# A change to a kernel

A Trainium2 kernel in raw Bass. Each change is traced through the code before it is run; then its result is given, and at the end why.

## The inputs

From the reference program:

~~~python
D_MODEL = 1024
BATCH = 1
SEQ = 512
DEPTH = 1
HEAD_DIM = 64
LRU_WIDTH = D_MODEL // 2
LRU_BLOCKS = 8
LRU_BLOCK_DIM = LRU_WIDTH // LRU_BLOCKS
CONV_WIDTH = 4
LRU_C = 8.0
NSA_HEADS = D_MODEL // 128
NSA_KV_HEADS = 2
NSA_GROUP = NSA_HEADS // NSA_KV_HEADS
NSA_WIDTH = NSA_HEADS * HEAD_DIM
NSA_KV_WIDTH = NSA_KV_HEADS * HEAD_DIM
CMP_LEN = 32
CMP_STRIDE = 16
SLC_LEN = 64
N_SELECT = 16
WINDOW = 512
SLC_Q_CHUNK = 32
FOX_HEADS = D_MODEL // 128
FOX_WIDTH = FOX_HEADS * HEAD_DIM
Q_BLOCK = 128
D_MIX = LRU_WIDTH + NSA_WIDTH + FOX_WIDTH
IN_SPLITS = (LRU_WIDTH, LRU_WIDTH,
             NSA_WIDTH, NSA_KV_WIDTH, NSA_KV_WIDTH, NSA_KV_WIDTH, NSA_KV_WIDTH, NSA_KV_WIDTH, NSA_KV_WIDTH,
             3 * NSA_HEADS, NSA_WIDTH,
             FOX_WIDTH, FOX_WIDTH, FOX_WIDTH, FOX_HEADS, FOX_WIDTH)
D_IN = sum(IN_SPLITS)
IN_OFFSETS = tuple(int(o) for o in np.cumsum(IN_SPLITS)[:-1])
NORM_EPS = 1e-6
NEG_INF = -1e30
FORCE_SCORE = 1e9
def setup_inputs(seed: int = 0) -> dict:
    key = jax.random.key(seed)
    ks = jax.random.split(key, 22)
    f32 = jnp.float32
    def nrm(k, shape, scale):
        return jax.random.normal(k, shape, f32) * scale
    L = DEPTH
    a0 = jax.random.uniform(ks[10], (L, LRU_WIDTH), f32, 0.9, 0.999)
    return {
        'x': nrm(ks[0], (BATCH, SEQ, D_MODEL), 1.0),
        'norm_g': 1.0 + nrm(ks[1], (L, D_MODEL), 0.1),
        'w_in': nrm(ks[2], (L, D_MODEL, D_IN), D_MODEL ** -0.5),
        'w_out': nrm(ks[3], (L, D_MIX, D_MODEL), D_MIX ** -0.5),
        'conv_w': nrm(ks[4], (L, CONV_WIDTH, LRU_WIDTH), CONV_WIDTH ** -0.5),
        'conv_b': nrm(ks[5], (L, LRU_WIDTH), 0.02),
        'lru_wa': nrm(ks[6], (L, LRU_BLOCKS, LRU_BLOCK_DIM, LRU_BLOCK_DIM), LRU_BLOCK_DIM ** -0.5),
        'lru_ba': nrm(ks[7], (L, LRU_WIDTH), 0.1),
        'lru_wx': nrm(ks[8], (L, LRU_BLOCKS, LRU_BLOCK_DIM, LRU_BLOCK_DIM), LRU_BLOCK_DIM ** -0.5),
        'lru_bx': nrm(ks[9], (L, LRU_WIDTH), 0.1),
        'lru_lambda': jnp.log(a0) - jnp.log1p(-a0),
        'nsa_q_g': 1.0 + nrm(ks[11], (L, HEAD_DIM), 0.1),
        'nsa_k_g': 1.0 + nrm(ks[12], (L, 3, HEAD_DIM), 0.1),
        'cmp_pe_k': nrm(ks[13], (L, CMP_LEN, HEAD_DIM), 0.1),
        'cmp_pe_v': nrm(ks[14], (L, CMP_LEN, HEAD_DIM), 0.1),
        'cmp_wk': nrm(ks[15], (L, CMP_LEN, HEAD_DIM, HEAD_DIM), (CMP_LEN * HEAD_DIM) ** -0.5),
        'cmp_wv': nrm(ks[16], (L, CMP_LEN, HEAD_DIM, HEAD_DIM), (CMP_LEN * HEAD_DIM) ** -0.5),
        'nsa_gate_b': nrm(ks[17], (L, 3 * NSA_HEADS), 0.1),
        'fox_q_g': 1.0 + nrm(ks[18], (L, HEAD_DIM), 0.1),
        'fox_k_g': 1.0 + nrm(ks[19], (L, HEAD_DIM), 0.1),
        'fox_f_b': 2.0 + nrm(ks[20], (L, FOX_HEADS), 0.5),
    }
def setup_inputs(seed=0):
    import zlib
    import numpy as np
    out = dict(_drawn_inputs(seed))
    spreads = {}
    factors = {'conv_b': 3.551,
     'lru_ba': 8.0,
     'lru_bx': 8.0,
     'nsa_q_g': 8.0,
     'nsa_k_g': 8.0,
     'cmp_pe_k': 8.0,
     'cmp_pe_v': 3.499,
     'nsa_gate_b': 8.0,
     'fox_q_g': 5.491,
     'fox_k_g': 5.369}
    for name, (base, spread) in spreads.items():
        noise = np.random.default_rng([zlib.crc32(name.encode()), seed]).standard_normal(out[name].shape)
        drawn = base * np.exp(spread * noise) if base else spread * noise
        out[name] = jnp.asarray(drawn.astype(out[name].dtype))
    for name, factor in factors.items():
        out[name] = (out[name] * factor).astype(out[name].dtype)
    return out
~~~

## The kernel

This version passes the check below. Parts that the changes do not touch are left out, as marked.

~~~python
from contextlib import ExitStack
import numpy as np
import concourse.bass as bass
from concourse import mybir
F32 = mybir.dt.float32
F32R = mybir.dt.float32r
BF16 = mybir.dt.bfloat16
ACT = mybir.ActivationFunctionType
ALU = mybir.AluOpType
AX = mybir.AxisListType
P = 128
SEQ, D = 512, 1024
HD = 64
KT = D // P
NT = SEQ // P
LRU_T = 512 // P
HEADS = 8
KVH = 2
GROUP = HEADS // KVH
CMP_LEN, CMP_STRIDE = 32, 16
N_CMP = (SEQ - CMP_LEN) // CMP_STRIDE + 1
CMP_PAD = 32
CONV = 4
D_MIX = 1536
ET = D_MIX // P
EPS = 1e-6
NEG = -1e30
CHUNKS = ([("u", j) for j in range(4)] + [("kc", 0), ("vc", 0), ("ks", 0), ("kw", 0)]
# ... lines 29 to 31 left out
N_IN = len(CHUNKS)
N_STREAM = N_IN + ET
AT = {x: c for c, x in enumerate(CHUNKS)}
NORMED = [c for c, (kind, _) in enumerate(CHUNKS) if kind in ("ks", "kw", "nq", "fq", "fk")]
TOKEN_MAJOR = {"vn": 3, "vf": 2}
FG_W = HEADS + 3 * HEADS
VN_W = 2 * KVH * HD + FG_W
VN_P = VN_W // TOKEN_MAJOR["vn"]
NSA_END = AT["zl", 3] + 1
FOX_END = AT["zn", 3] + 1
RAW, HL = 3, 4
AHEAD = 3
T_LAG, V_LAG = 5, 7
VISITS = {0: (0,), 3: tuple(range(1, NT))}
TILES = (1, 2, 0, 0, 3, 1, 2, 3)
S_RING, P_RING, M_RING, R_RING = 4, 6, 8, 4
KEYS = 3 * P
PT_W = (NT - 1) * KEYS + NT * P
MIDDLE = 3
COLS = {"u": 0, "zl": 512, "nq": 1024, "kc": 1536, "vc": 1664, "ks": 1792, "vs": 1920, "kw": 2048, "vw": 2176,
        "gl": 2304, "zn": 2328, "fq": 2840, "fk": 3352, "vf": 3864, "fl": 4376, "zf": 4384}
CH = {}
# ... lines 54 to 59 left out
CH_W = _at
IDENT, BLOCK, CAUSAL, CMPMASK, CONST_W = 0, P, 2 * P, 3 * P, 3 * P + NT * CMP_PAD
FIRST_Z = AT["zn", 0]
TAIL_AT = (AT["kc", 0], AT["kc", 0], AT["vc", 0], AT["vc", 0], AT["ks", 0], AT["kw", 0], AT["vf", 2], AT["vf", 2])
OUT_ORDER = (2, 1, 0, 3)
STACK_LAG = 6
POOL_SQUARES = (1, 3, 5)
VECTOR_SQUARES = tuple(k for k in range(KT) if k not in POOL_SQUARES)
GAIN = {"ks": "ks_g", "kw": "kw_g", "nq": "nq_g", "fq": "fq_g", "fk": "fk_g"}
def program(nc, xT, x_tok, w_in, w_out, chan, const, lru_w, cmp_w, out):
    ctx = ExitStack()
    with ctx:
        def sem(name):
            return ctx.enter_context(nc.semaphore(name))
        def sb(name, shape, dt=F32, where=ctx):
            return where.enter_context(nc.sbuf_tensor(name, shape, dt))
# ... lines 76 to 80 left out
        ident, block_mean = (cst[:, o:o + P] for o in (IDENT, BLOCK))
# ... lines 82 to 91 left out
        qr = sb("qr", [P, 2, SEQ])
        sq = sb("sq", [P, SEQ])
        std = sb("std", [P, SEQ])
        work = sb("work", [P, SEQ])
# ... lines 96 to 142 left out
                    probs = sb("probs", [P, P_RING - 2, SEQ], F32, w)
                    pT = sb("pT", [P, 2, 2, PT_W], F32, w)
            with ExitStack() as m:
                q_fox = sb("q_fox", [P, HEADS, SEQ], F32R, m)
                kh_fox = sb("kh_fox", [P, HEADS, SEQ], F32R, m)
                kl_fox = sb("kl_fox", [P, HEADS, SEQ], F32R, m)
            with ExitStack() as m:
                yh = sb("yh", [P, ET, SEQ], F32R, m)
                yl = sb("yl", [P, ET, SEQ], F32R, m)
        with ExitStack() as v:
            x_res = sb("x_res", [P, NT, D], F32, v)
            y_out = sb("y_out", [P, NT, D], F32, v)
        bank = [ctx.enter_context(nc.psum_tensor(f"bank{i}", [P, SEQ], F32)) for i in range(8)]
        PROJ = (bank[6], bank[0], bank[1])
        AUX_A, AUX_B, MEAN = bank[2], bank[3], bank[4]
        NORM_W = bank[5]
        SCORE = (bank[4], bank[5], bank[6], bank[0])
        PT = (bank[7], bank[1])
        PTB = len(PT)
        OUT = (bank[2], bank[3])
        x_loaded = [sem(f"x_loaded{k}") for k in range(KT)]
        const_loaded, chan_loaded = sem("const_loaded"), sem("chan_loaded")
        lru_w_loaded, cmp_w_loaded = sem("lru_w_loaded"), sem("cmp_w_loaded")
        raw_loaded = [sem(f"raw_loaded{i}") for i in range(RAW)]
        wh_ready, wl_ready, w_used = sem("wh_ready"), sem("wl_ready"), sem("w_used")
        xh_ready, xl_ready, x_sq = sem("xh_ready"), sem("xl_ready"), sem("x_sq")
        x_sq_pool, x_sq_used = sem("x_sq_pool"), sem("x_sq_used")
        std_ready = sem("std_ready")
        rstd_ready, rstd_T, rcol_ready = sem("rstd_ready"), sem("rstd_T"), sem("rcol_ready")
        small_consts = sem("small_consts")
        proj_done, proj_read = sem("proj_done"), sem("proj_read")
        pad_ready = sem("pad_ready")
        conv_first, conv_done = sem("conv_first"), sem("conv_done")
        lru_gates, lru_sig, lru_tau = sem("lru_gates"), sem("lru_sig"), sem("lru_tau")
        lam_act, csp_ready = sem("lam_act"), sem("csp_ready")
        zl_sig, zl_done, sel_ready = sem("zl_sig"), sem("zl_done"), sem("sel_ready")
        ones_ready = sem("ones_ready")
        lru_sqrt, lru_seed = sem("lru_sqrt"), sem("lru_seed")
        lru_ix, lru_ixs, lru_h, lru_out = sem("lru_ix"), sem("lru_ixs"), sem("lru_h"), sem("lru_out")
        fg_sum, fg_act, gates_ready = sem("fg_sum"), sem("fg_act"), sem("gates_ready")
        log_ready, log_T, log_placed, c_ready = sem("log_ready"), sem("log_T"), sem("log_placed"), sem("c_ready")
        kv_shifted = [sem("kv_shifted_k"), sem("kv_shifted_v")]
        pe_placed, cmp_prod, cmp_moved = sem("pe_placed"), sem("cmp_prod"), sem("cmp_moved")
        cmp_evac, cmp_sq, cmp_mean, cmp_std = sem("cmp_evac"), sem("cmp_sq"), sem("cmp_mean"), sem("cmp_std")
        k_cmp_n, k_cmp_hr, k_cmp_ready = sem("k_cmp_n"), sem("k_cmp_hr"), sem("k_cmp_ready")
        v_cmp_T, v_cmp_ready = sem("v_cmp_T"), sem("v_cmp_ready")
        sq_ready, norm_mean, norm_seed = sem("sq_ready"), sem("norm_mean"), sem("norm_seed")
        normed, h_ready, l_ready, stacked = sem("normed"), sem("h_ready"), sem("l_ready"), sem("stacked")
        cmp_s, cmp_shift, cmp_exp, cmp_p = sem("cmp_s"), sem("cmp_shift"), sem("cmp_exp"), sem("cmp_p")
        cmp_pT, cmp_pT_sb, cmp_o, cmp_o_read = sem("cmp_pT"), sem("cmp_pT_sb"), sem("cmp_o"), sem("cmp_o_read")
        s_ready, max_ready, p_ready = sem("s_ready"), sem("max_ready"), sem("p_ready")
        rcp_ready, p_scaled = sem("rcp_ready"), sem("p_scaled")
        pT_ready, pT_dve, pT_act = sem("pT_ready"), sem("pT_dve"), sem("pT_act")
        av_done, pair_done = sem("av_done"), sem("pair_done")
        z_sig, y_ready = sem("z_sig"), sem("y_ready")
        yh_ready, yl_ready = sem("yh_ready"), sem("yl_ready")
        out_sum, out_ready, res_loaded, stored = sem("out_sum"), sem("out_ready"), sem("res_loaded"), sem("stored")
        def chain(eng, name):
            s, n = sem(name), [0]
            def link(ins):
                n[0] += 1
                ins.then_inc(s, 1)
                eng().wait_ge(s, n[0])
            return link
        def proj_units(c):
            return sum(1 if k not in TOKEN_MAJOR else NT if j % TOKEN_MAJOR[k] == 0 else 0 for k, j in CHUNKS[:c])
        def width(c):
            return KT * VN_P if c < N_IN and CHUNKS[c][0] == "vn" else D
        def proj_bank(unit):
            first = max(proj_units(c) for c in (0, NSA_END, FOX_END) if proj_units(c) <= unit)
            return PROJ[(unit - first) % len(PROJ)]
        def wait_bank(eng, unit):
            if unit >= len(PROJ):
                eng.wait_ge(proj_read, unit - len(PROJ) + 1)
        def nth_normed(c):
            return NORMED.index(c)
        def stack_copies(c):
            return sum(0 if CHUNKS[x][0] in ("nq", "fq") else 4 for x in NORMED[:c])
        def pool_square(k):
            return (sq, work, std)[POOL_SQUARES.index(k)][:, :]
        def half_of(s):
            return slice(s * HD, (s + 1) * HD)
        def key_planes(c, s):
            kind, j = CHUNKS[c]
            if kind == "fk":
                return kh_fox[:, 2 * j + s, :], kl_fox[:, 2 * j + s, :]
            k = s + (KVH if kind == "kw" else 0)
            return kh_nsa[:, k, :], kl_nsa[:, k, :]
        def operand_parts(c, s):
            kind, j = CHUNKS[c]
            own, other = half_of(s), half_of(1 - s)
            if kind in ("nq", "fq"):
                q = (q_nsa if kind == "nq" else q_fox)[:, 2 * j + s, :]
                return q[own, :], q[other, :]
            return tuple(plane[own, :] for plane in key_planes(c, s))
        def wait_slot(eng, c):
            k = c - HL
            if k >= N_IN:
                eng.wait_ge(w_used, k - N_IN + 1)
            elif k >= 0:
                eng.wait_ge(proj_done, proj_units(k + 1))
        pairs = [("nsa", i, b) for i in range(HEADS // 2) for b in (1, 2)] + [("fox", i, 0) for i in range(HEADS // 2)]
        PAIR_UNITS = 2 * NT
        NSA_UNITS, UNITS = HEADS * PAIR_UNITS, len(pairs) * PAIR_UNITS
        def unit(u):
            w, r = divmod(u, PAIR_UNITS)
            group, i, b = pairs[w]
            return group, 2 * i + r % 2, b, TILES[r]
        def scores_of(u):
            group, h, b, _ = unit(u)
            if group == "nsa":
                k = 2 * (b - 1) + h // GROUP
                return q_nsa[:, h, :], kh_nsa[:, k, :], kl_nsa[:, k, :]
            return q_fox[:, h, :], kh_fox[:, h, :], kl_fox[:, h, :]
        def values_of(w, side):
            group, i, b = pairs[w]
            h = 2 * i + side
            if group == "nsa":
                k = 2 * (b - 1) + h // GROUP
                return v_nsa[:, :, k * HD:(k + 1) * HD]
            return v_fox[:, :, h * HD:(h + 1) * HD]
        def out_of(w):
            group, i, _ = pairs[w]
            return i + (HEADS // 2 if group == "fox" else 0)
        def by_token(ap):
            return ap.rearrange("p (t q) -> p t q", t=NT)
        def older_outputs(i):
            return (2 * (i - 4), 2 * (i - 4) + 1)
        def split_outputs(e):
            order = [x for i in range(4, 8) for x in older_outputs(i) + ((LRU_T + i - 1,) if i > 4 else ())]
            return (order + [LRU_T + 7]).index(e) + 1
        def z_raw(i):
            return qr[:, i % 2, :] if i < 4 else probs[:, i - 4, :]
        def z_gated(i):
            return sq[:, :] if i < 4 else pT[:, (i - 4) // 2, i % 2, 0:SEQ]
        def output_tile(e):
            if e < LRU_T:
                return lambda y: y[:, e, :], y_lru[:, e, :]
            i = e - LRU_T
            return lambda y: y[:, e, :], o_nsa[:, i, :]
        def copied_by_act(u):
            return unit(u)[3] >= NT - 2
        def wait_pT(eng, u):
            if copied_by_act(u):
                eng.wait_ge(pT_act, sum(copied_by_act(x) for x in range(u + 1)))
            else:
                eng.wait_ge(pT_dve, sum(not copied_by_act(x) for x in range(u + 1)))
        def wait_pT_buffer(eng, u):
            w = u // PAIR_UNITS
            if w >= 2:
                eng.wait_ge(av_done, NT * (w - 1))
        def probs_of(u, a, b):
            slot = u % P_RING
            spare = {P_RING - 2: work, P_RING - 1: std}
            return spare[slot][:, a:b] if slot in spare else probs[:, slot, a:b]
        def pT_of(u):
            t = unit(u)[3]
            return pT[:, u // PAIR_UNITS % 2, u % 2, t * KEYS:t * KEYS + (t + 1) * P]
        def steps(first, last):
            return [(s, (lambda u: u if first <= u < last else None)) for s in range(first, last + V_LAG + PAIR_UNITS)]
        def values_step(first, last, s):
            w, r = divmod(s - V_LAG - PAIR_UNITS, PAIR_UNITS)
            return (w, VISITS[r]) if r in VISITS and first <= w * PAIR_UNITS < last else None
        def half_windows(i):
            return (AUX_A if i == 0 else AUX_B)[:, 0:(KVH + 1) * CMP_PAD].rearrange("p (g n) -> p g n", g=KVH + 1)
        block = ctx.enter_context(nc.Block())
        @block.sync
        def _(sp):
            def load_w(c):
                if c >= N_STREAM:
                    return
                if c >= RAW:
                    sp.wait_ge(wl_ready, c - RAW + 1)
                src = (w_in[c] if c < N_IN else w_out[c - N_IN])[:, 0:width(c)]
                sp.dma_start(raw[:, c % RAW, 0:width(c)], src).then_inc(raw_loaded[c % RAW], 16)
            def stack(c):
                n = nth_normed(c)
                sp.wait_ge(h_ready, 2 * n + 2)
                sp.wait_ge(l_ready, n + 1)
                for s in range(2):
                    own, other = half_of(s), half_of(1 - s)
                    for plane in key_planes(c, s):
                        sp.dma_start(plane[other, :].bitcast(F32), plane[own, :].bitcast(F32)).then_inc(stacked, 16)
            def pair_up(i):
                sp.wait_ge(proj_read, proj_units(AT["kc" if i == 0 else "vc", 0]) + 1)
                for g in range(KVH):
                    half = slice(g * HD, (g + 1) * HD)
                    sp.dma_start(kv_pair[0:HD, i, g, :], kv_cm[half, i, :]).then_inc(kv_shifted[i], 16)
                    sp.dma_start(kv_pair[HD:P, i, g, 0:SEQ - 1], kv_cm[half, i, 1:SEQ]).then_inc(kv_shifted[i], 16)
            for k in range(KT):
                sp.dma_start(x_raw[:, k, :], xT[:, k, :]).then_inc(x_loaded[k], 16)
                if k == 0:
                    sp.dma_start(chn[:, :], chan).then_inc(chan_loaded, 16)
                if k == KT // 2 - 1:
                    load_w(0)
            load_w(1)
            load_w(2)
            sp.dma_start(cst[:, :], const).then_inc(const_loaded, 16)
            sp.dma_start(cmp_w_sb[:, :, :, :], cmp_w).then_inc(cmp_w_loaded, 16)
            load_w(3)
            sp.wait_ge(xl_ready, KT)
            sp.wait_ge(x_sq, len(VECTOR_SQUARES))
            sp.wait_ge(x_sq_pool, len(POOL_SQUARES))
            sp.dma_start(lru_w_sb[:, :, :, :], lru_w).then_inc(lru_w_loaded, 16)
            for c in range(4, N_STREAM + 6):
                load_w(c)
                k = c - 5
                if 0 <= k < N_IN:
                    if CHUNKS[k][0] in ("kc", "vc"):
                        pair_up(0 if CHUNKS[k][0] == "kc" else 1)
                k = c - STACK_LAG
                if 0 <= k < N_IN and CHUNKS[k][0] in ("ks", "kw", "fk"):
                    stack(k)
                if c == N_IN + 4:
                    sp.wait_ge(proj_done, proj_units(N_IN))
                    sp.dma_start(x_res[:, :, :], x_tok).then_inc(res_loaded, 16)
            for n, t in enumerate(OUT_ORDER):
                for half in range(2):
                    cols = slice(half * 512, (half + 1) * 512)
                    sp.wait_ge(out_ready, 2 * n + half + 1)
                    sp.dma_start(out[t * P:(t + 1) * P, cols], y_out[:, t, cols]).then_inc(stored, 16)
            sp.wait_ge(stored, 16 * 2 * NT)
        @block.gpsimd
        def _(pool):
            nc.gpsimd.memset(ones, 1.0).then_inc(ones_ready, 1)
            nc.gpsimd.memset(eps1[:, :], EPS)
            nc.gpsimd.memset(half_eps[:, 0:1], -0.5 * EPS)
            nc.gpsimd.memset(half_eps[:, 1:2], -32 * EPS)
            nc.gpsimd.memset(eps64[:, :], 64 * EPS)
            nc.gpsimd.memset(one1[:, :], 1.0)
            nc.gpsimd.memset(c_parts[:, :], 0.0)
            nc.gpsimd.memset(k_cmp[:, :, :], 0.0)
            nc.gpsimd.memset(mask_row[:, 0:SEQ - P], 0.0)
            nc.gpsimd.memset(v_cmp[:, :, :], 0.0)
            nc.gpsimd.memset(v_blocks[:, :, :], 0.0).then_inc(small_consts, 1)
            for k in POOL_SQUARES:
                pool.wait_ge(x_loaded[k], 16)
                nc.gpsimd.tensor_tensor(pool_square(k), x_raw[:, k, :], x_raw[:, k, :], ALU.mult).then_inc(x_sq_pool, 1)
            nc.gpsimd.memset(kv_pair[:, :, KVH, :], 0.0).then_inc(pe_placed, 1)
            pool.wait_ge(pe_placed, 1)
            pool.wait_ge(chan_loaded, 16)
            for i, name in enumerate(("pe_k", "pe_v")):
                nc.gpsimd.tensor_copy(kv_pair[:, i, KVH, 0:CMP_LEN:2],
                                      chn[:, CH[name]:CH[name] + CMP_LEN // 2]).then_inc(pe_placed, 1)
            pool.wait_ge(xl_ready, KT)
            pool.wait_ge(x_sq, len(VECTOR_SQUARES))
            for j in range(LRU_T):
                nc.gpsimd.memset(u_pad[j][:, 0:CONV - 1], 0.0).then_inc(pad_ready, 1)
            def scale_probs(first, last):
                for u in range(first, last):
                    group, h, b, t = unit(u)
                    q, n = u // 2, (t + 1) * P
                    pool.wait_ge(rcp_ready, q + 1)
                    p = probs_of(u, 0, n)
                    gate = gates[:, t, HEADS + 3 * h + b:HEADS + 3 * h + b + 1] if group == "nsa" else one1[:, :]
                    nc.gpsimd.tensor_scalar(p, p, rcp[:, q % R_RING, u % 2:u % 2 + 1], gate,
                                            ALU.mult, ALU.mult).then_inc(p_scaled, 1)
            pool.wait_ge(small_consts, 1)
            def gate_input(j):
                pool.wait_ge(lru_sig, 2 * j + 2)
                nc.gpsimd.tensor_tensor(ig[j][:, :], ig[j][:, :], xc[j][:, :], ALU.mult).then_inc(lru_ix, 1)
            def scale_input(j):
                pool.wait_ge(lru_sqrt, j + 1)
                pool.wait_ge(lru_ix, j + 1)
                nc.gpsimd.tensor_tensor(ig[j][:, :], ig[j][:, :], u_pad[j][:, 0:SEQ], ALU.mult).then_inc(lru_ixs, 1)
            for j in range(LRU_T - 1):
                gate_input(j)
            for j in range(LRU_T - 1):
                scale_input(j)
            gate_input(LRU_T - 1)
            pool.wait_ge(gates_ready, 1)
            scale_probs(0, NSA_UNITS)
            scale_input(LRU_T - 1)
            scale_probs(NSA_UNITS, UNITS)
        @block.scalar
        def _(act):
            link = chain(lambda: act, "act_chain")
            def split_ahead(c):
                if c + AHEAD != AT["vn", 2]:
                    split(c + AHEAD)
            def split(c):
                if c >= N_STREAM:
                    return
                act.wait_ge(raw_loaded[c % RAW], 16 * (c // RAW + 1))
                wait_slot(act, c)
                act.activation(wh[:, c % HL, 0:width(c)], raw[:, c % RAW, 0:width(c)], ACT.Copy).then_inc(wh_ready, 1)
            def ch(name, j=0):
                return chn[:, CH[name] + j:CH[name] + j + 1]
            def rsqrt_seed(x, scale, y, y2, w, rows=P):
                big = scale != 1.0
                link(act.activation(y, x, ACT.Ln, bias=(eps64 if big else eps1)[0:rows, :], scale=scale))
                link(act.activation(y, y, ACT.Exp, scale=-0.5))
                act.activation(y2, y, ACT.Square)
                return act.activation(w, x, ACT.Identity, bias=half_eps[0:rows, int(big):int(big) + 1],
                                      scale=-0.5 * scale)
            def before(c):
                kind, j = CHUNKS[c]
                if kind == "u":
                    act.wait_ge(proj_read, proj_units(c) + 1)
                    if j == 0:
                        act.wait_ge(pad_ready, LRU_T)
                    act.activation(xc[j][:, :], u_pad[j][:, 0:SEQ], ACT.Identity, bias=ch("conv_b", j),
                                   scale=ch("conv_w", j)).then_inc(conv_first, 1)
                if kind == "zl":
                    act.wait_ge(proj_read, proj_units(c) + 1)
                    if j >= 1:
                        act.wait_ge(zl_done, j)
                    act.activation(sq[:, :], y_lru[:, j, :], ACT.Sigmoid).then_inc(zl_sig, 1)
                if c in NORMED:
                    act.wait_ge(proj_read, proj_units(c) + 1)
                    n = nth_normed(c)
                    if n >= 1:
                        act.wait_ge(norm_mean, n)
                    act.activation(sq[:, :], qr[:, n % 2, :], ACT.Square).then_inc(sq_ready, 1)
            def after(c):
                kind, j = CHUNKS[c]
                if kind == "u":
                    if j == 0:
                        act.wait_ge(csp_ready, 1)
                    act.wait_ge(lru_gates, j + 1)
                    act.activation(tau[j][:, :], AUX_A[:, :], ACT.Sigmoid, bias=ch("ba", j)).then_inc(lru_sig, 1)
                    act.activation(ig[j][:, :], AUX_B[:, :], ACT.Sigmoid, bias=ch("bx", j)).then_inc(lru_sig, 1)
                    act.wait_ge(lru_sig, 2 * j + 2)
                    act.activation(tau[j][:, :], tau[j][:, :], ACT.Tanh,
                                   scale=csp[:, 0, j:j + 1]).then_inc(lru_tau, 1)
            def norm_seeds(c):
                kind = CHUNKS[c][0]
                if c in NORMED:
                    n = nth_normed(c)
                    act.wait_ge(norm_mean, n + 1)
                    eighth = kind in ("nq", "fq")
                    if n >= 1:
                        act.wait_ge(normed, n)
                    rsqrt_seed(MEAN[:, :], 64.0 if eighth else 1.0, std[:, :], work[:, :],
                               NORM_W[:, :]).then_inc(norm_seed, 1)
            def norm_high(c):
                kind, j = CHUNKS[c]
                if c in NORMED:
                    n = nth_normed(c)
                    act.wait_ge(normed, n + 1)
                    if kind == "fq" and j == 0:
                        act.wait_ge(s_ready, NSA_UNITS)
                    for s in range(2):
                        high, _ = operand_parts(c, s)
                        act.activation(high, qr[half_of(s), n % 2, :], ACT.Copy).then_inc(h_ready, 1)
            def lru_block(js):
                act.wait_ge(lru_tau, max(js) + 1)
                act.wait_ge(conv_done, max(js) + 1)
                for j in js:
                    act.activation(u_pad[j][:, 0:SEQ], tau[j][:, :], ACT.Sqrt, scale=4.0).then_inc(lru_sqrt, 1)
                act.preload_act_table_set("natural_log_exp_and_others")
                for j in js:
                    act.wait_ge(lru_ix, j + 1)
                    link(act.activation(xc[j][:, :], tau[j][:, :], ACT.Ln, bias=one1[:, :]))
                    act.activation(xc[j][:, :], xc[j][:, :], ACT.Exp, scale=-1.0).then_inc(lru_seed, 1)
            def cmp_move(i):
                act.wait_ge(cmp_prod, i + 1)
                if i == 1:
                    act.wait_ge(cmp_evac, 1)
                act.activation(cmp_late[:, :, :], half_windows(i)[HD:P], ACT.Copy).then_inc(cmp_moved, 1)
            def read_tokens(c, first, last):
# ... lines 504 to 506 left out
                for t in range(first, last):
                    unit = proj_units(c) + t
                    if t == 0:
                        act.wait_ge(proj_read, unit)
                        act.wait_ge(rcol_ready, 1)
                    act.wait_ge(proj_done, unit + 1)
                    dst = v_nsa[:, t, :] if kind == "vn" else v_fox[:, t, j * P:(j + 2) * P]
                    act.activation(dst, proj_bank(unit)[:, 0:VN_W if kind == "vn" else 2 * P], ACT.Copy,
                                   scale=rstd_col[:, t:t + 1]).then_inc(proj_read, 1)
            def gate_exps():
                act.wait_ge(fg_sum, 1)
                act.activation(gates[:, :, HEADS:], fg[:, :, HEADS:], ACT.Exp, scale=-1.0).then_inc(fg_act, 1)
                act.activation(gates[:, :, 0:HEADS], fg[:, :, 0:HEADS], ACT.Abs).then_inc(fg_act, 1)
                act.wait_ge(fg_act, 2)
                link(act.activation(gates[:, :, 0:HEADS], gates[:, :, 0:HEADS], ACT.Exp, scale=-1.0))
                act.activation(gates[:, :, 0:HEADS], gates[:, :, 0:HEADS], ACT.Ln, bias=one1[:, :]).then_inc(fg_act, 1)
            def place_log():
                act.wait_ge(log_T, 1)
                act.wait_ge(sel_ready, 1)
                for t in range(NT):
                    act.activation(log_f[:, t * P:(t + 1) * P], PT[0][t * FG_W:t * FG_W + HEADS, 0:P],
                                   ACT.Copy).then_inc(log_placed, 1)
            def cmp_out_read(t):
                act.wait_ge(cmp_o, t + 1)
                act.activation(o_nsa[:, :, t * P:(t + 1) * P],
                               OUT[t % 2][:, :].rearrange("p (i q) -> p i q", i=HEADS // 2),
                               ACT.Copy).then_inc(cmp_o_read, 1)
            def z_gate(c):
                i = c - FIRST_Z
                act.wait_ge(proj_read, proj_units(c) + 1)
                if 1 <= i < 4:
                    act.wait_ge(y_ready, i)
                if i == 4:
                    act.wait_ge(av_done, NT * len(pairs))
                act.activation(z_gated(i), z_raw(i), ACT.Sigmoid).then_inc(z_sig, 1)
            def older_high(i):
                for e in older_outputs(i):
                    dst, src = output_tile(e)
                    act.activation(dst(yh), src, ACT.Copy).then_inc(yh_ready, 1)
            def fox_high(i):
                act.wait_ge(y_ready, i + 1)
                act.activation(yh[:, LRU_T + i, :], z_raw(i), ACT.Copy).then_inc(yh_ready, 1)
# ... lines 549 to 561 left out
            def attention(first, last):
                for s, inside in steps(first, last):
                    u = inside(s - T_LAG)
                    if u is not None and copied_by_act(u):
                        act.wait_ge(pT_ready, u + 1)
                        wait_pT_buffer(act, u)
                        act.activation(pT_of(u), PT[u % PTB][:, 0:(unit(u)[3] + 1) * P], ACT.Copy).then_inc(pT_act, 1)
                    if inside(s) is not None:
                        unit_exp(s)
                    if s == 7:
                        cmp_out_read(NT - 1)
# ... lines 573 to 668 left out
        def _(dve):
            link = chain(lambda: dve, "dve_chain")
            def ch(name, j=0):
                return chn[:, CH[name] + j:CH[name] + j + 1]
            def evac(c):
                kind, j = CHUNKS[c]
                unit = proj_units(c)
                if c >= 1 and CHUNKS[c - 1][0] in TOKEN_MAJOR:
                    dve.wait_ge(proj_read, unit)
                dve.wait_ge(proj_done, unit + 1)
                if kind == "u":
# ... lines 680 to 684 left out
                elif kind in ("zn", "zf"):
                    i = c - FIRST_Z
                    dst = z_raw(i)
                    if i == 0:
                        dve.wait_ge(l_ready, len(NORMED))
                    elif 2 <= i < 4:
                        dve.wait_ge(y_ready, i - 1)
                    elif i == 4:
                        dve.wait_ge(pT_ready, UNITS)
                else:
                    n = nth_normed(c)
                    dst = qr[:, n % 2, :]
                    if n >= 2:
                        dve.wait_ge(l_ready, n - 1)
                dve.tensor_tensor(dst, proj_bank(unit)[:, :], rstd_bc[:, :], ALU.mult).then_inc(proj_read, 1)
            def before(c):
                kind, j = CHUNKS[c]
# ... lines 702 to 714 left out
            def split_low(c):
                if c >= N_STREAM:
                    return
                dve.wait_ge(wh_ready, c + 1)
                cols = slice(0, width(c))
                dve.tensor_tensor(wl[:, c % HL, cols], raw[:, c % RAW, cols], wh[:, c % HL, cols].bitcast(F32),
                                  ALU.subtract).then_inc(wl_ready, 1)
            def zl_gate(j):
                dve.wait_ge(zl_sig, j + 1)
                dve.tensor_tensor(y_lru[:, j, :], y_lru[:, j, :], sq[:, :], ALU.mult).then_inc(zl_done, 1)
            def lru_output(j):
                dve.wait_ge(zl_done, j + 1)
                dve.wait_ge(lru_h, j + 1)
                dve.tensor_tensor(y_lru[:, j, :], y_lru[:, j, :], u_pad[j][:, 0:SEQ], ALU.mult).then_inc(lru_out, 1)
            def norm(c):
                kind, j = CHUNKS[c]
                if c in NORMED:
                    n = nth_normed(c)
                    dve.wait_ge(norm_seed, n + 1)
                    link(dve.tensor_tensor(work[:, :], work[:, :], NORM_W[:, :], ALU.mult))
                    link(dve.scalar_tensor_tensor(std[:, :], work[:, :], 1.5, std[:, :], ALU.add, ALU.mult))
                    dve.scalar_tensor_tensor(qr[:, n % 2, :], qr[:, n % 2, :], ch(GAIN[kind]), std[:, :], ALU.mult,
                                             ALU.mult).then_inc(normed, 1)
            def low_parts(c):
                if c in NORMED:
                    n = nth_normed(c)
                    for s in range(2):
                        high, low = operand_parts(c, s)
                        dve.wait_ge(h_ready, 2 * n + s + 1)
                        ins = dve.tensor_tensor(low, qr[half_of(s), n % 2, :], high.bitcast(F32), ALU.subtract)
                    ins.then_inc(l_ready, 1)
            def gate_sums():
                dve.wait_ge(proj_read, proj_units(AT["vn", 2]))
                bias = chn[:, CH["fg_b"]:CH["fg_b"] + FG_W].unsqueeze(1).broadcast_to([P, NT, FG_W])
                dve.tensor_tensor(fg[:, :, :], fg, bias, ALU.add).then_inc(fg_sum, 1)
            def branch_gates():
                dve.wait_ge(fg_act, 1)
                link(dve.tensor_scalar(gates[:, :, HEADS:], gates[:, :, HEADS:], 1.0, None, ALU.add))
                dve.reciprocal(gates[:, :, HEADS:], gates[:, :, HEADS:]).then_inc(gates_ready, 1)
                dve.wait_ge(gates_ready, 1)
            def log_sigmoid():
                f = fg[:, :, 0:HEADS]
                dve.wait_ge(fg_act, 3)
                link(dve.tensor_scalar(f, f, 0.0, None, ALU.min))
                dve.tensor_tensor(gates[:, :, 0:HEADS], f, gates[:, :, 0:HEADS], ALU.subtract).then_inc(log_ready, 1)
            def forget_gates():
                one, b = std[96:96 + HEADS, :], work[0:HEADS, :]
                mid = std[0:HEADS, :].bitcast(BF16)[:, 0:SEQ]
                dve.wait_ge(normed, len(NORMED))
                dve.wait_ge(log_placed, NT)
                link(dve.memset(one, 1.0))
# ... lines 766 to 773 left out
            def lru_tail(j, half):
                t, h, g, d = tau[j][:, :], u_pad[j][:, 0:SEQ], ig[j][:, :], xc[j][:, :]
                if half == 0:
                    dve.wait_ge(lru_seed, j + 1)
                    dve.wait_ge(lru_ixs, j + 1)
                    link(dve.scalar_tensor_tensor(h, t, 1.0, d, ALU.add, ALU.mult))
                    link(dve.scalar_tensor_tensor(d, h, 2.0, d, ALU.subtract, ALU.mult))
                    return
                link(dve.scalar_tensor_tensor(t, t, 1.0, d, ALU.subtract, ALU.mult))
                link(dve.scalar_tensor_tensor(g, g, -1.0, d, ALU.mult, ALU.mult))
                dve.tensor_tensor_scan(h, t, g, 0.0, ALU.mult, ALU.add).then_inc(lru_h, 1)
            def lru_tails(c):
                for i, step in enumerate(TAIL_AT):
                    if step == c:
                        lru_tail(i // 2, i % 2)
            def cmp_out(i):
                dve.wait_ge(cmp_moved, i + 1)
                dve.wait_ge(small_consts, 1)
                early, late, pe_sum = half_windows(i)[0:HD], cmp_late[:, :, :], cmp_late[:, KVH, 0:1]
                link(dve.tensor_tensor(pe_sum, early[:, KVH, 0:1], late[:, KVH, 1:2], ALU.add))
                dve.scalar_tensor_tensor((k_cmp if i == 0 else v_cmp)[:, :, 0:N_CMP], early[:, 0:KVH, 0:N_CMP], pe_sum,
                                         late[:, 0:KVH, 1:N_CMP + 1], ALU.add, ALU.add).then_inc(cmp_evac, 1)
            def v_cmp_blocks():
                dve.wait_ge(v_cmp_T, 1)
                for r in range(GROUP):
                    dve.tensor_copy(v_blocks[32 * r:32 * r + 32, :, r * HD:(r + 1) * HD],
                                    AUX_B[0:CMP_PAD, 0:KVH * HD].rearrange("p (g d) -> p g d", g=KVH)).then_inc(v_cmp_ready, 1)
            def cmp_transposed(t):
                dve.wait_ge(cmp_pT, t + 1)
                if t == 0:
                    dve.wait_ge(normed, 6)
                else:
                    dve.wait_ge(cmp_o, t)
                dve.tensor_copy(std[:, 0:2 * P], PT[0][:, 0:2 * P]).then_inc(cmp_pT_sb, 1)
            def cmp_norm():
                dve.wait_ge(cmp_std, 1)
                kc, ks, ky, kw = (x[:, :, :].rearrange("p g n -> p (g n)") for x in (k_cmp, k_cmp_sq, k_cmp_y, k_cmp_w))
                link(dve.tensor_tensor(ks, ks, kw, ALU.mult))
                link(dve.scalar_tensor_tensor(ky, ks, 1.5, ky, ALU.add, ALU.mult))
                dve.scalar_tensor_tensor(kc, kc, ch("kcmp_g")[0:HD], ky, ALU.mult, ALU.mult).then_inc(k_cmp_n, 1)
                dve.wait_ge(k_cmp_hr, 2)
                for half in (slice(0, HD), slice(HD, P)):
                    dve.tensor_tensor(k_cmp_l[half], k_cmp[:, :, :], k_cmp_h[0:HD].bitcast(F32),
                                      ALU.subtract).then_inc(k_cmp_ready, 1)
# ... lines 818 to 844 left out
            def z_times_o(c):
                i = c - FIRST_Z
                z = z_raw(i)
                dve.wait_ge(pair_done, i + 1)
                dve.wait_ge(z_sig, i + 1)
                link(dve.tensor_tensor(z, z, z_gated(i), ALU.mult))
                if i < 4:
                    dve.tensor_tensor(o_nsa[:, i, :], z, o_nsa[:, i, :], ALU.mult).then_inc(y_ready, 1)
                else:
                    dve.tensor_tensor(z, z, o_fox[:, i - 4, :], ALU.mult).then_inc(y_ready, 1)
            def older_low(i):
                for e in older_outputs(i):
                    dst, src = output_tile(e)
                    dve.wait_ge(yh_ready, split_outputs(e))
                    dve.tensor_tensor(dst(yl), src, dst(yh).bitcast(F32), ALU.subtract).then_inc(yl_ready, 1)
            def fox_low(i):
                dve.wait_ge(yh_ready, split_outputs(LRU_T + i))
                dve.tensor_tensor(yl[:, LRU_T + i, :], z_raw(i), yh[:, LRU_T + i, :].bitcast(F32),
                                  ALU.subtract).then_inc(yl_ready, 1)
            def finish_pair(w):
                group, i, b = pairs[w]
                if b == 1:
                    return
                dve.wait_ge(av_done, NT * (w + 1))
                o = OUT[out_of(w) % 2][:, :]
                if group == "nsa":
                    if i == 0:
                        dve.wait_ge(cmp_o_read, NT)
                    dve.tensor_tensor(o_nsa[:, i, :], o, o_nsa[:, i, :], ALU.add).then_inc(pair_done, 1)
                else:
                    dve.tensor_copy(o_fox[:, i, :], o).then_inc(pair_done, 1)
# ... lines 876 to 1021 left out
        def _(pe):
            def project(c):
                kind, j = CHUNKS[c]
                slot = c % HL
                if kind in TOKEN_MAJOR:
# ... lines 1027 to 1031 left out
                    for t in range(NT):
# ... lines 1033 to 1036 left out
                        for k in range(KT):
                            pe.matmul(dst, xh[:, k, toks], hi[:, k], start=(k == 0), stop=False)
                            pe.matmul(dst, xh[:, k, toks], lo[:, k], start=False, stop=False)
                            mm = pe.matmul(dst, xl[:, k, toks], hi[:, k], start=False, stop=(k == KT - 1))
                        mm.then_inc(proj_done, 1)
                        if t == 0:
                            head_mean(c - 1)
# ... lines 1044 to 1048 left out
                for k in range(KT):
                    if k == KT // 2 + 1 and c - 1 in NORMED:
                        head_mean(c - 1)
                    if k == 3 and c == AT["zl", 0]:
                        cmp_scores(0)
                    if c == 0:
                        pe.wait_ge(xl_ready, k + 1)
                    hi, lo = wh[:, slot, k * P:(k + 1) * P], wl[:, slot, k * P:(k + 1) * P]
                    pe.matmul(dst, hi, xh[:, k, :], start=(k == 0), stop=False)
                    pe.matmul(dst, hi, xl[:, k, :], start=False, stop=False)
                    mm = pe.matmul(dst, lo, xh[:, k, :], start=False, stop=(k == KT - 1))
                mm.then_inc(proj_done, 1)
            def head_mean(c):
                n = nth_normed(c)
                pe.wait_ge(sq_ready, n + 1)
                if n >= 1:
                    pe.wait_ge(norm_seed, n)
                pe.matmul(MEAN[:, :], block_mean, sq[:, :], start=True, stop=True).then_inc(norm_mean, 1)
            def gates_of(j):
                pe.wait_ge(conv_done, j + 1)
                if j >= 1:
                    pe.wait_ge(lru_sig, 2 * j)
                if j == 0:
                    pe.wait_ge(lru_w_loaded, 16)
                pe.matmul(AUX_A[:, :], lru_w_sb[:, 0, j, :], xc[j][:, :], start=True, stop=True)
                pe.matmul(AUX_B[:, :], lru_w_sb[:, 1, j, :], xc[j][:, :], start=True, stop=True)\
                    .then_inc(lru_gates, 1)
            def compress(i):
                pe.wait_ge(kv_shifted[i], 64)
                pe.wait_ge(pe_placed, 3)
                pe.wait_ge(cmp_w_loaded, 16)
                for j in range(CMP_STRIDE // 2):
                    mm = pe.matmul(half_windows(i), cmp_w_sb[:, i, j, :], kv_pair[:, i, :, 2 * j::CMP_STRIDE],
                                   start=(j == 0), stop=(j == CMP_STRIDE // 2 - 1))
                mm.then_inc(cmp_prod, 1)
            def cmp_scores(t):
                if t == 0:
                    pe.wait_ge(k_cmp_ready, 2)
                    pe.wait_ge(l_ready, 6)
                    pe.wait_ge(stacked, 16 * stack_copies(6))
                    pe.wait_ge(normed, 6)
                if t >= 2:
                    pe.wait_ge(cmp_shift, t - 1)
                for h in range(HEADS):
                    dst = SCORE[t % 2][:, 2 * h * CMP_PAD:2 * (h + 1) * CMP_PAD].rearrange("p (i n) -> p i n", i=2)
                    mm = pe.matmul(dst, q_nsa[:, h, t * P:(t + 1) * P], k_cmp_parts[:, h // GROUP, :, :],
                                   start=True, stop=True)
                mm.then_inc(cmp_s, 1)
            def cmp_transpose(t):
                pe.wait_ge(cmp_p, t + 1)
                if t == 0:
                    pe.wait_ge(rcol_ready, 1)
                if t >= 1:
                    pe.wait_ge(cmp_pT_sb, t)
                for g in range(KVH):
                    mm = pe.transpose(PT[0][:, g * P:(g + 1) * P], qr[:, t % 2, g * P:(g + 1) * P], ident)
                mm.then_inc(cmp_pT, 1)
            def cmp_values(t):
                pe.wait_ge(cmp_pT_sb, t + 1)
                if t == 0:
                    pe.wait_ge(v_cmp_ready, GROUP)
                if t >= 2:
                    pe.wait_ge(cmp_o_read, t - 1)
                for i in range(HEADS // 2):
                    g, r = divmod(i, GROUP // 2)
                    mm = pe.matmul(OUT[t % 2][:, i * P:(i + 1) * P], v_blocks[:, g, r * P:(r + 1) * P],
                                   std[:, g * P:(g + 1) * P], start=True, stop=True)
                mm.then_inc(cmp_o, 1)
            def unit_scores(u):
                group, h, _, t = unit(u)
# ... lines 1119 to 1124 left out
                if u in (2, NSA_UNITS + 2):
                    pe.wait_ge(proj_read, proj_units(NSA_END if u == 2 else FOX_END) - 1)
                if u in (3, NSA_UNITS + 3):
                    pe.wait_ge(proj_read, proj_units(NSA_END if u == 3 else FOX_END))
                dst, q = SCORE[u % S_RING], q[:, t * P:(t + 1) * P]
                if group == "fox":
                    pe.matmul(dst[:, 0:n], head_sel[:, h, :], c_parts[:, 0:n], start=True, stop=False)
                pe.matmul(dst[:, 0:n], q, kh[:, 0:n], start=(group == "nsa"), stop=False)
                pe.matmul(dst[:, 0:n], q, kl[:, 0:n], start=False, stop=True).then_inc(s_ready, 1)
            def unit_transpose(u):
                pe.wait_ge(p_scaled, u + 1)
                if u >= PTB:
                    wait_pT(pe, u - PTB)
                for j in range(unit(u)[3] + 1):
                    cols = slice(j * P, (j + 1) * P)
                    mm = pe.transpose(PT[u % PTB][:, cols], probs_of(u, j * P, (j + 1) * P), ident)
                mm.then_inc(pT_ready, 1)
# ... lines 1142 to 1256 left out
def pack(x, norm_g, w_in, w_out, conv_w, conv_b, lru_wa, lru_ba, lru_wx, lru_bx, lru_lambda, nsa_q_g, nsa_k_g,
# ... lines 1258 to 1271 left out
    def put(name, a):
        a = np.asarray(a)
        chan[0:a.shape[0], CH[name]:CH[name] + a.shape[1]] = a
# ... lines 1275 to 1281 left out
    put("fg_b", np.tile(np.concatenate([fox_f_b[0], nsa_gate_b[0]]), (P, 1)))
# ... lines 1283 to 1298 left out
def constants():
    c = np.zeros((P, CONST_W), np.float32)
    i = np.arange(P)
    c[:, IDENT:IDENT + P] = np.eye(P)
    c[:, BLOCK:BLOCK + P] = (i[:, None] // HD == i[None, :] // HD) / HD
    c[:, CAUSAL:CAUSAL + P] = np.where(i[None, :] > i[:, None], NEG, 0.0)
    n = np.arange(CMP_PAD)
    for t in range(NT):
        seen = (n[None, :] * CMP_STRIDE + CMP_LEN - 1 <= (t * P + i)[:, None]) & (n[None, :] < N_CMP)
        c[:, CMPMASK + t * CMP_PAD:CMPMASK + (t + 1) * CMP_PAD] = np.where(seen, 0.0, NEG)
        c[:, CMPMASK + t * CMP_PAD + N_CMP] = NEG / 10
    return c
def kernel(**inputs):
# ... lines 1312 to 1315 left out
    for name, a in pack(**{k: np.asarray(v) for k, v in inputs.items()}).items():
        a = np.ascontiguousarray(a)
        arrays[f"in_{name}"] = a
        args.append(nc.dram_tensor(f"in_{name}", a.shape, mybir.dt.from_np(a.dtype), kind="ExternalInput").ap())
    y = nc.dram_tensor("out_y", (SEQ, D), F32, kind="ExternalOutput").ap()
# ... lines 1321 to 1324 left out
~~~

## The check

Each version is built for the chip and then run in the instruction-level simulator with its race detector on. The run must end, and the outputs must be finite and agree with the reference within bounds. A version can fail by a data race, a semaphore race, a deadlock, NaN or inf, wrong values, a read of memory that it has not written, or a refusal by the build. The simulator fills memory that was never written with NaN and refuses most reads of bytes that still belong to an earlier tile. The race detector takes semaphore waits and drains, with what follows from them, as order. Queue order serves between TensorE's matmuls and transposes, except in the row-tile case below; on another engine it does not order a compute instruction's write after an earlier compute instruction's read, whatever the distance. It also counts as data races, when nothing orders them, two engines on one PSUM bank and 32-partition quadrant, reads included; two matmuls from different row tiles of one tiling mode into one bank and quadrant; and two Pool instructions in which different Q7 cores both read or both write the same 16 partitions, the cores being counted from each operand's start partition. A wait on an engine's compute instruction covers its earlier compute instructions. Most reads of SBUF or PSUM bytes last written under another tensor's name are refused, padding included.

## Change 1, to the kernel above

~~~diff
--- before.py
+++ after.py
@@ -152,10 +152,14 @@
         with ExitStack() as v:
             x_res = sb("x_res", [P, NT, D], F32, v)
             y_out = sb("y_out", [P, NT, D], F32, v)
-        bank = [ctx.enter_context(nc.psum_tensor(f"bank{i}", [P, SEQ], F32)) for i in range(8)]
+        banks = [ctx.enter_context(nc.psum_tensor(f"bank{i}", [P, SEQ], F32)) for i in range(4)]
+        norm_banks = ctx.enter_context(nc.psum_tensor("norm_banks", [P, 2 * SEQ], F32))
+        bank = ([b[:, :] for b in banks] + [norm_banks[:, 0:SEQ], norm_banks[:, SEQ:2 * SEQ]]
+                + [ctx.enter_context(nc.psum_tensor(f"bank{i}", [P, SEQ], F32))[:, :] for i in (6, 7)])
         PROJ = (bank[6], bank[0], bank[1])
         AUX_A, AUX_B, MEAN = bank[2], bank[3], bank[4]
-        NORM_W = bank[5]
+        quarters = norm_banks[:, :].rearrange("p (b c) -> p b c", b=4)
+        HEAD_MEAN, NORM_W = quarters[:, 0::3, :], quarters[:, 1:3, :]
         SCORE = (bank[4], bank[5], bank[6], bank[0])
         PT = (bank[7], bank[1])
         PTB = len(PT)
@@ -186,7 +190,7 @@
         cmp_evac, cmp_sq, cmp_mean, cmp_std = sem("cmp_evac"), sem("cmp_sq"), sem("cmp_mean"), sem("cmp_std")
         k_cmp_n, k_cmp_hr, k_cmp_ready = sem("k_cmp_n"), sem("k_cmp_hr"), sem("k_cmp_ready")
         v_cmp_T, v_cmp_ready = sem("v_cmp_T"), sem("v_cmp_ready")
-        sq_ready, norm_mean, norm_seed = sem("sq_ready"), sem("norm_mean"), sem("norm_seed")
+        sq_ready, sq_swapped, norm_mean, norm_seed = sem("sq_ready"), sem("sq_swapped"), sem("norm_mean"), sem("norm_seed")
         normed, h_ready, l_ready, stacked = sem("normed"), sem("h_ready"), sem("l_ready"), sem("stacked")
         cmp_s, cmp_shift, cmp_exp, cmp_p = sem("cmp_s"), sem("cmp_shift"), sem("cmp_exp"), sem("cmp_p")
         cmp_pT, cmp_pT_sb, cmp_o, cmp_o_read = sem("cmp_pT"), sem("cmp_pT_sb"), sem("cmp_o"), sem("cmp_o_read")
@@ -220,6 +224,8 @@
             return sum(0 if CHUNKS[x][0] in ("nq", "fq") else 4 for x in NORMED[:c])
         def pool_square(k):
             return (sq, work, std)[POOL_SQUARES.index(k)][:, :]
+        def early_late(ap):
+            return ap.rearrange("p (b c) -> p b c", b=2)
         def half_of(s):
             return slice(s * HD, (s + 1) * HD)
         def key_planes(c, s):
@@ -405,14 +411,30 @@
                 pool.wait_ge(lru_sqrt, j + 1)
                 pool.wait_ge(lru_ix, j + 1)
                 nc.gpsimd.tensor_tensor(ig[j][:, :], ig[j][:, :], u_pad[j][:, 0:SEQ], ALU.mult).then_inc(lru_ixs, 1)
+            def swapped_squares(c):
+                n = nth_normed(c)
+                pool.wait_ge(proj_read, proj_units(c) + 1)
+                if n >= 1:
+                    pool.wait_ge(norm_mean, n)
+                for s in range(2):
+                    x = qr[half_of(s), n % 2, SEQ // 2:]
+                    nc.gpsimd.tensor_tensor(sq[half_of(1 - s), SEQ // 2:], x, x, ALU.mult).then_inc(sq_swapped, 1)
+                pool.wait_ge(sq_swapped, 2 * n + 2)
             for j in range(LRU_T - 1):
                 gate_input(j)
             for j in range(LRU_T - 1):
                 scale_input(j)
             gate_input(LRU_T - 1)
-            pool.wait_ge(gates_ready, 1)
-            scale_probs(0, NSA_UNITS)
-            scale_input(LRU_T - 1)
+            pool.wait_ge(lru_ix, LRU_T)
+            for c in NORMED:
+                if c == AT["fq", 0]:
+                    pool.wait_ge(gates_ready, 1)
+                    scale_probs(0, NSA_UNITS)
+                    pool.wait_ge(p_scaled, NSA_UNITS)
+                if c == AT["fk", 1]:
+                    scale_input(LRU_T - 1)
+                    pool.wait_ge(lru_ixs, LRU_T)
+                swapped_squares(c)
             scale_probs(NSA_UNITS, UNITS)
         @block.scalar
         def _(act):
@@ -453,7 +475,7 @@
                     n = nth_normed(c)
                     if n >= 1:
                         act.wait_ge(norm_mean, n)
-                    act.activation(sq[:, :], qr[:, n % 2, :], ACT.Square).then_inc(sq_ready, 1)
+                    act.activation(sq[:, 0:SEQ // 2], qr[:, n % 2, 0:SEQ // 2], ACT.Square).then_inc(sq_ready, 1)
             def after(c):
                 kind, j = CHUNKS[c]
                 if kind == "u":
@@ -473,8 +495,8 @@
                     eighth = kind in ("nq", "fq")
                     if n >= 1:
                         act.wait_ge(normed, n)
-                    rsqrt_seed(MEAN[:, :], 64.0 if eighth else 1.0, std[:, :], work[:, :],
-                               NORM_W[:, :]).then_inc(norm_seed, 1)
+                    rsqrt_seed(HEAD_MEAN, 64.0 if eighth else 1.0, early_late(std[:, :]), early_late(work[:, :]),
+                               NORM_W).then_inc(norm_seed, 1)
             def norm_high(c):
                 kind, j = CHUNKS[c]
                 if c in NORMED:
@@ -731,7 +753,8 @@
                 if c in NORMED:
                     n = nth_normed(c)
                     dve.wait_ge(norm_seed, n + 1)
-                    link(dve.tensor_tensor(work[:, :], work[:, :], NORM_W[:, :], ALU.mult))
+                    w = early_late(work[:, :])
+                    link(dve.tensor_tensor(w, w, NORM_W, ALU.mult))
                     link(dve.scalar_tensor_tensor(std[:, :], work[:, :], 1.5, std[:, :], ALU.add, ALU.mult))
                     dve.scalar_tensor_tensor(qr[:, n % 2, :], qr[:, n % 2, :], ch(GAIN[kind]), std[:, :], ALU.mult,
                                              ALU.mult).then_inc(normed, 1)
@@ -1061,9 +1084,15 @@
             def head_mean(c):
                 n = nth_normed(c)
                 pe.wait_ge(sq_ready, n + 1)
+                pe.wait_ge(sq_swapped, 2 * n + 2)
                 if n >= 1:
-                    pe.wait_ge(norm_seed, n)
-                pe.matmul(MEAN[:, :], block_mean, sq[:, :], start=True, stop=True).then_inc(norm_mean, 1)
+                    pe.wait_ge(normed, n)
+                for b in range(2):
+                    for s in range(2):
+                        rows, dst = half_of(s), half_of(s if b == 0 else 1 - s)
+                        mm = pe.matmul(HEAD_MEAN[dst, b, :], block_mean[rows, rows], early_late(sq[:, :])[rows, b, :],
+                                       start=True, stop=True)
+                mm.then_inc(norm_mean, 1)
             def gates_of(j):
                 pe.wait_ge(conv_done, j + 1)
                 if j >= 1:
~~~

### Trace

1. The diff, hunk by hunk.
- PSUM: banks 0-3, then `norm_banks` (4 KiB, banks 4 and 5), then banks 6 and 7. `bank` now holds APs. `HEAD_MEAN` is quarters 0 and 3; `NORM_W` is quarters 1 and 2.
- New semaphore `sq_swapped`; new helper `early_late`.
- Pool: `swapped_squares(c)` writes the late columns of `sq` with halves exchanged. `gates_ready`, `scale_probs` and `scale_input(3)` move into a loop over `NORMED`.
- ACT: Square covers columns 0-255 only, and `rsqrt_seed` gets 3-D operands.
- DVE: the first product in `norm` becomes 3-D.
- PE: `head_mean` waits on `sq_swapped` and `normed`, and issues four 64x64 matmuls.

2. Addresses. A quarter is 256 fp32, or 1 KiB. Quarter 0 is bank 4 columns 0-255, quarter 1 is bank 4 columns 256-511, quarter 2 is bank 5 columns 0-255, quarter 3 is bank 5 columns 256-511. The total is 4+2+2 = 8 banks, exactly PSUM. `[:, 0::3, :]` picks indices 0 and 3. Each matmul output is 256 columns inside one bank. `OUT[..][:, :]` and `PT[0][..]` still index 2-D views.

3. Are the means right? For b=0, rows s hold squares of half s and the destination is half s. For b=1, Pool wrote `sq[half_of(1 - s), 256:]` from `qr[half_of(s)]`, so rows 0-63 hold squares of half 1, and s=0 sends them to partitions 64-127. Rows 64-127 go to 0-63. `block_mean[rows, rows]` is a 64x64 block of 1/64 both times. The late and early halves both land on their own heads.

4. Do row tiles clash? The four matmuls are rows 0-63 to bank 4 quadrants 0,1; rows 64-127 to bank 4 quadrants 2,3; rows 0-63 to bank 5 quadrants 2,3; rows 64-127 to bank 5 quadrants 0,1. The Trainium skill's PSUM page makes the conflict one of bank and quadrant; no pair here shares both. Each `start=True` clears bits over its own bank and two quadrants, without touching data or the ACT-written quarters.

5. Engine conflicts in banks 4 and 5, which now both hold means and `NORM_W`. For n=0, PE writes, `norm_mean` reaches 1, ACT reads and writes, `norm_seed` reaches 1, DVE reads, and `normed` reaches 1. For n=1, PE waits `normed` 1, which covers the DVE read and, through it, ACT. For n=13 PE waits `normed` 13. The old `norm_seed` wait would not have covered DVE; the new one does.

6. Can PE's wait on `normed` deadlock? `head_mean(c)` sits inside `project(c + 1)`, before its `proj_done` unless chunk c+1 is in `TOKEN_MAJOR`. Would DVE reach `norm(c-1)` only after `evac(c + 1)`? Inside a run of normed chunks `evac` has `dve.wait_ge(l_ready, n - 1)` for n >= 2; for chunk c+1 that demands the low parts of c-1, hence its norm, earlier on DVE. Thus `norm(c-1)` precedes `evac(c + 1)`. At the end of a run (fk3, with its mean in vf2), norm of fk2 depends on already issued means. No cycle is found.

7. Other users of the banks. `cmp_scores(0)` waits `normed` 6, clearing nq3's DVE read from bank 4. It is issued at zl0, k=3, ahead of any k=5 mean, so nq3 is not directly before zl0. At fq0, n=6: ACT's Square follows its attention exps in program order, and `sq_ready` 7 carries those. The waits at the start of fox scores are in omitted lines. Bank 5 was already read by DVE's norm there, and bank 4 has the same reader now. Omitted uses of `MEAN` cannot be checked.

8. `sq` bytes. Pool waits `proj_read` for c and `norm_mean` n, so for n=1 the PE read of squares 0 is over before Pool overwrites. ACT's columns 0-255 and Pool's 256-511 are disjoint. For n=0, the first `pool_square` data is consumed before rstd, which precedes this `proj_read`. For n=6, DVE's `zl_gate` readers of `sq` lie before DVE's fq0 evacuation, as ACT's write already needed. PE waits `sq_ready` n+1 and `sq_swapped` 2n+2 (2, 14, 28), so both writers are covered.

9. `qr` bytes. Could DVE's in-place norm overtake Pool's read? `norm` waits `norm_seed` n+1, which follows `norm_mean` n+1, which follows `sq_swapped` 2n+2. That chain closes it.

10. Q7 cores. s=0 reads partitions 0-63 and writes 64-127 with cores 0-3; s=1 reads 64-127 and writes 0-63 with cores 0-3. The two share no read or written partitions. Against full-width neighbours cores differ (core 4 against core 0 on 64-79). Before the loop, `lru_ix` 4 waits on `gate_input(3)`, which follows `scale_input(2)`. After each call stands `sq_swapped` 2n+2. Before fq0 stands `p_scaled` 64; before fk1's squares stands `lru_ixs` 4. The GPSIMD page's warning that consecutive Pool instructions are no barrier is met by a completion wait at every width change.

11. Pool order and deadlock. Squares of ks wait behind `scale_input(0..2)`, needing `lru_sqrt` 3. DVE's `lru_tail(0, 0)` at kc already needs `lru_seed` 1, and `lru_block` issues every Sqrt of its group before any seed; the Pool loops suggest a group of 0, 1, 2. NSA `scale_probs` come before fq0 in Pool, and fq0's norm uses `std` and `work`, which are probability slots, so attention is finished first. `scale_input(3)` is now before fk1's squares and needs ACT's `lru_block` for 3. Its place is omitted; the tail at vf2 only bounds it later. A later position than fk1's seeds would hang, but no printed line shows that.

12. Operands. ACT's x, y, y2 and w are all [P,2,256]. b=0 maps to columns 0-255 and quarter 1, b=1 to 256-511 and quarter 2, so the flat `work` and `std` afterwards agree. DVE has one PSUM input. Pool touches only SBUF. Reading two banks in one instruction is something the advanced-details page allows on trn2. PSUM writes are fp32. Both matmul operands start at the same partition, 0 or 64.

13. Weighing. No printed line gives a race, a wrong value or a refusal. The riskiest new access is PE's mean write into banks whose other quarters DVE reads; `pe.wait_ge(normed, n)` closes it. The remaining doubt is the hidden ACT place of the last LRU block and hidden uses of `MEAN`. The forecast is a pass.

Verdict before the run: it passes the check (chance of passing: 79 in 100).

### Result

The version passed the check. It also gave the right result on a Trainium2 chip.

## Why change 1 passed

A near version failed with a data race:

~~~text
RaceCondition: Serialization hazard (Pool instruction with Q7 core 4 writing SBUF partitions 64-79 then Pool instruction with Q7 core 0 writing SBUF partitions 64-79): the earlier instruction is Pool instruction #33 and engine Pool is only synchronized with Pool instructions through #31 when the current instruction issues; two Q7 cores both reading, or both writing, the same 16 SBUF partitions at the same time can corrupt data and hang the Pool engine (seen on trn2 hardware). Make the Pool engine wait for the earlier instruction's completion before it issues the current one.
Earlier instruction:
[cut]
~~~

From that version to this one:

~~~diff
--- before.py
+++ after.py
@@ -420,4 +420,5 @@
                     x = qr[half_of(s), n % 2, SEQ // 2:]
                     nc.gpsimd.tensor_tensor(sq[half_of(1 - s), SEQ // 2:], x, x, ALU.mult).then_inc(sq_swapped, 1)
+                pool.wait_ge(sq_swapped, 2 * n + 2)
             for j in range(LRU_T - 1):
                 gate_input(j)
@@ -425,10 +426,13 @@
                 scale_input(j)
             gate_input(LRU_T - 1)
+            pool.wait_ge(lru_ix, LRU_T)
             for c in NORMED:
                 if c == AT["fq", 0]:
                     pool.wait_ge(gates_ready, 1)
                     scale_probs(0, NSA_UNITS)
+                    pool.wait_ge(p_scaled, NSA_UNITS)
                 if c == AT["fk", 1]:
                     scale_input(LRU_T - 1)
+                    pool.wait_ge(lru_ixs, LRU_T)
                 swapped_squares(c)
             scale_probs(NSA_UNITS, UNITS)
~~~

The weak place is Pool's change of partition width. `swapped_squares` writes `sq[half_of(1 - s), SEQ // 2:]`. For s=0 that operand starts at partition 64, so Q7 core 0 writes 64-79. The multiplies and scalings around it start at partition 0, so core 4 writes 64-79. The message gives the deciding rule: Pool must wait for the earlier instruction's completion before another core writes the same 16 partitions.

The near version lacked `pool.wait_ge(lru_ix, LRU_T)`, `pool.wait_ge(p_scaled, NSA_UNITS)`, `pool.wait_ge(lru_ixs, LRU_T)` and the `sq_swapped` wait inside the function. The message's order, core 4 then core 0, is a full-width write followed by the s=0 square. Likely it is `gate_input(LRU_T - 1)` before the squares of ks, the first such place; the printed part of the message names no operands. `lru_ix` reaching 4 closes it.

The `p_scaled` wait for 64 guards fq0, and the `lru_ixs` wait for 4 guards fk1. `pool.wait_ge(sq_swapped, 2 * n + 2)` covers the reverse change, from the shifted write back to full width. Which of these three is needed on its own is not run.

The trace in hindsight. The forecast was right. Step 10 decided it: it counted cores from each operand's start ("core 4 against core 0 on 64-79") and named all four waits. Recounted: 14 entries of `NORMED`, so `sq_swapped` ends at 28; `NSA_UNITS` is 8 x 8 = 64. Steps 6, 7, 8 and 11 leaned on left-out chunk order or left-out placement. The pass settles step 11's doubt that ACT's last `lru_block` might come too late for the squares of fk1, and step 7's doubt about hidden users of `MEAN`. The chip result was also right.

To carry over. When a Pool compute instruction is given an operand starting at partition 64 among full-width ones, list each change of start partition in Pool's order and, wherever different Q7 cores would both read or both write the same 16 partitions, find a completion wait on the earlier instruction or an explicit drain, in both directions.
